# A change to a kernel

A Trainium2 kernel in raw Bass. Each change is traced through the code before it is run; then its result is given, and at the end why.

## The inputs

From the reference program:

~~~python
D_MODEL = 1024
BATCH = 1
SEQ = 512
DEPTH = 1
CTX_LEN = 256
GRID_W = 64
EXPAND = 2
D_INNER = EXPAND * D_MODEL
D_FOURIER = D_INNER // 4
FOURIER_GROUP = 64
N_FOURIER_GROUPS = D_FOURIER // FOURIER_GROUP
D_SSD = D_INNER - D_FOURIER
SSD_HEAD_DIM = 64
N_SSD_HEADS = D_SSD // SSD_HEAD_DIM
N_BC_GROUPS = 4
HEADS_PER_GROUP = N_SSD_HEADS // N_BC_GROUPS
D_STATE = 128
CONV_K = 3
CONV_CH = D_SSD + 2 * N_BC_GROUPS * D_STATE
CHUNK = 128
D_PROJ = 2 * D_FOURIER + D_SSD + CONV_CH + 2 * N_SSD_HEADS
PROJ_SPLITS = (D_FOURIER, 2 * D_FOURIER, 2 * D_FOURIER + D_SSD, 2 * D_FOURIER + D_SSD + CONV_CH)
EPS = 1e-6
DEPTH_2 = 2
HEAD_DIM = 64
HG_HEADS = 4
HG_WIDTH = HG_HEADS * HEAD_DIM
HG_CHUNK = 64
ATT_HEADS = 8
ATT_KV_HEADS = 2
ATT_WIDTH = ATT_HEADS * HEAD_DIM
ATT_KV_WIDTH = ATT_KV_HEADS * HEAD_DIM
WINDOW = 128
ROPE_THETA = 10000.0
SG_GROUPS = 4
SG_WIDTH = SG_GROUPS * HEAD_DIM
SG_CHUNK = 128
MIX_WIDTH = HG_WIDTH + ATT_WIDTH + SG_WIDTH
D_FF = 2816
N_NORMS = 8
def setup_inputs(seed=0):
    out = dict(first_inputs(seed))
    for name, value in second_inputs(seed + 1).items():
        if name != "x":
            out[name + "_2"] = value
    return out
def setup_inputs(seed=0):
    import zlib
    import numpy as np
    out = dict(_drawn_inputs(seed))
    spreads = {}
    factors = {'ctx': 8.0,
     'c_ctx': 8.0,
     'conv_b': 4.689,
     'd_skip': 4.04,
     'ssd_norm_w': 2.971,
     'b_fourier': 24.215,
     'attn_sinks_2': 8.0,
     'sg_ln_gain_2': 3.16,
     'hgrn_norm_gain_2': 3.584}
    for name, (base, spread) in spreads.items():
        noise = np.random.default_rng([zlib.crc32(name.encode()), seed]).standard_normal(out[name].shape)
        drawn = base * np.exp(spread * noise) if base else spread * noise
        out[name] = __import__('jax').numpy.asarray(drawn.astype(out[name].dtype))
    for name, factor in factors.items():
        out[name] = (out[name] * factor).astype(out[name].dtype)
    return out
~~~

## The kernel

This version passes the check below. Parts that the changes do not touch are left out, as marked.

~~~python
from contextlib import ExitStack
import numpy as np
import concourse.bass as bass
from concourse import mybir
F32 = mybir.dt.float32
F32R = mybir.dt.float32r
I32 = mybir.dt.int32
U8 = mybir.dt.uint8
ALU = mybir.AluOpType
ACT = mybir.ActivationFunctionType
AX = mybir.AxisListType
P = 128
# ... lines 13 to 25 left out
RING_STAGES = ("gu", "down", "out2", "gate", "proj")
UNIT = 8
DEPTH = 2
# ... lines 29 to 57 left out
for _layer in range(DEPTH):
    STREAM += [(("gu", _layer, 0), 2 * FT, KT), (("down", _layer, 0), KT, FT),
               (("in2", _layer), IN_T, KT), (("out2", _layer), KT, KT),
               (("gu", _layer, 1), 2 * FT, KT), (("down", _layer, 1), KT, FT),
               (("gate", _layer), KT, KT), (("proj", _layer), KT, PLE_T)]
WHOLE_UNITS = ADA_T * KT // UNIT
# ... lines 64 to 67 left out
def stream_plan(stages):
    first, tile, block, tiles = {}, {}, 0, 0
# ... lines 70 to 73 left out
    units = -(-block // UNIT)
    return first, tile, -(-units // SLOTS) * SLOTS
def accumulators(stages):
    bank, earlier, last, ring = [], [], {}, 0
    for name, n, _ in stages:
        if name[0] == "out2":
            ring = 0
        for m in range(n):
# ... lines 82 to 85 left out
            elif name[0] == "in2" and m == LEADS:
                bank.append(5)
            elif name == "out1":
# ... lines 89 to 103 left out
    def done(self, name, *keys, bank_of=None):
        s = self.sem(name)
        self.n[name] += 1
        for key in keys:
            assert (name, key) not in self.values, (name, key)
            self.values[name, key] = self.n[name]
        if bank_of is not None:
            self.freed[bank_of] = (name, self.n[name])
        return s, 1
    def after(self, name, key):
        if self.counted is None:
            return self.sem(name), 1
        return self.sem(name), self.counted[0][name, key]
# ... lines 117 to 128 left out
def fixed_tables():
# ... lines 130 to 144 left out
    for n, b in enumerate(LEVELS):
# ... lines 146 to 164 left out
def build(nc, a, out, counted, stages):
    first_block, first_tile, units = stream_plan(stages)
    acc_of, earlier = accumulators(stages)
    ctx = ExitStack()
    with ctx:
        ev = Events(nc, ctx, counted)
        done, after, bank_free = ev.done, ev.after, ev.bank_free
        base = -(-nc.sbuf_base // 32) * 32
        def at(name, offset, shape, dt=F32):
            return nc.alloc_sbuf_tensor_at(name, [P, *shape], dt, offset=base + offset)
        def loads(*names):
            return {n: ctx.enter_context(nc.semaphore(f"loaded_{n}")) for n in names}
        KB = 1024
        raw = at("raw", 0, [SLOTS, UNIT, P])
        whi = at("whi", 12 * KB, [SLOTS, UNIT, P], F32R)
        wlo = at("wlo", 24 * KB, [SLOTS, UNIT, P], F32R)
# ... lines 181 to 185 left out
        DYN = CONST + 15 * KB
# ... lines 187 to 193 left out
        par2 = at("par2", CONST + 6 * KB, [DEPTH, P2_COLS])
        lower = at("lower", CONST + 6 * KB + 640, [DEPTH, 2, 2])
# ... lines 196 to 207 left out
        MX = DYN + 39 * KB
        gate_b = at("gate_b", MX, [2, SEQ])
        key_k = at("key_k", MX + 4 * KB, [2, SEQ])
        diff = at("diff", MX + 8 * KB, [2, SEQ])
        q_dec = at("q_dec", MX + 12 * KB, [2, SEQ])
        k_dec = at("k_dec", MX + 16 * KB, [2, SEQ])
        hg_att = at("hg_att", MX + 20 * KB, [4, SEQ])
        k_tok = at("k_tok", MX + 28 * KB, [2, 4, P])
        v_tok = at("v_tok", MX + 32 * KB, [2, 4, P])
        state = at("state", MX + 36 * KB, [3, 2, P])
        tot = at("tot", MX + 48 * KB, [2, 4])
        e_tot = at("e_tot", MX + 48 * KB + 32, [2, 4])
# ... lines 220 to 230 stand in the diff
        ctx_raw = at("ctx_raw", DYN + 56 * KB, [KT, CTX])
        ctx_hi = at("ctx_hi", DYN + 40 * KB, [KT, CTX], F32R)
        ctx_lo = at("ctx_lo", DYN + 48 * KB, [KT, CTX], F32R)
        x_sq = at("x_sq", DYN, [KT, SEQ])
# ... lines 235 to 259 left out
        y_tok = [at(f"y_tok{g}", DYN + o * KB, [4, GC]) for g, o in enumerate((52, 58, 70, 24))]
# ... lines 261 to 280 left out
        ada_raw = [at(f"ada_raw{i}", o, [UNIT, P]) for i, o in
                   enumerate((36 * KB, 40 * KB, 44 * KB, DYN + 72 * KB, DYN + 76 * KB, DYN + 36 * KB, DYN + 88 * KB))]
        ada_hi = at("ada_hi", 48 * KB, [ADA_SPLIT, UNIT, P], F32R)
        ada_lo = at("ada_lo", 64 * KB, [ADA_SPLIT, UNIT, P], F32R)
# ... lines 285 to 288 left out
        join = at("join", DYN + 24 * KB + 192, [2])
        x_total = [inv_rms, sq_sum]
        ctx_total = at("ctx_total", DYN + 27 * KB, [CTX])
# ... lines 292 to 298 stand in the diff
        rot = table[:, C_ROT:C_ROT + P]
        banks = ctx.enter_context(nc.psum_tensor("banks", [P, 8, SEQ], F32))
        bank = [banks[:, i] for i in range(8)]
        acc = bank
        norm_bank = bank[4]
# ... lines 304 to 309 stand in the diff
        ctx_bank = [norm_bank, mix_bank[0]]
        raw_loaded = [ctx.enter_context(nc.semaphore(f"raw_loaded{i}")) for i in range(SLOTS)]
        ada_landed = [ctx.enter_context(nc.semaphore(f"ada_loaded{i}")) for i in range(ADA_SLOTS)]
        unit_split = ctx.enter_context(nc.semaphore("unit_split"))
        ld = loads("par1", "ctx", "dft_c", "dft_t", "x_again", "table", "masks", "par2", "pos", "h", *[f"mix{i}" for i in range(DEPTH)],
                   *[f"ple{i}" for i in range(DEPTH)])
# ... lines 316 to 324 left out
        def units_at(stage, m):
            return first_block[stage] // UNIT + m
# ... lines 327 to 344 left out
        def _(pool):
            unit_high = ev.sem("unit_high")
            split = [WHOLE_UNITS]
            def low_part(i):
                for s in (slice(n, n + 2) for n in range(0, UNIT, 2)):
# ... lines 350 to 357 left out
            def own_terms(g):
                pool.wait_ge(*after("cb_diag", ("x_own", g)))
                pool.tensor_tensor(y_tok[g][:, :, :].rearrange("p i (h f) -> p i h f", f=64),
                                   x_tok[:, :, g * GC:(g + 1) * GC].rearrange("p i (h f) -> p i h f", f=64),
                                   dt_tok[:, :, 6 * g:6 * g + 6].unsqueeze(3).broadcast_to([P, 4, 6, 64]), ALU.mult)\
# ... lines 363 to 375 left out
            for v in range(-6, HEADS):
                g, j = divmod(v + 6, 6)
                if g < GROUPS:
# ... lines 379 to 382 left out
                    elif j <= 4:
# ... lines 384 to 388 left out
            def low_rounds(upto):
                low_parts(min(upto, split[0] + (WHOLE_UNITS - split[0]) % SLOTS))
                begin, end = (split[0] - WHOLE_UNITS) // SLOTS, (upto - WHOLE_UNITS) // SLOTS
                if begin < end:
                    with pool.Fori(begin, end) as r:
                        for i in range(SLOTS):
                            pool.wait_ge(unit_high, r * SLOTS + (i + 1))
                            low_part(i).then_inc(unit_split, 1)
# ... lines 397 to 402 stand in the diff
        def mix1_hi(t):
            return xhi[:, t] if t < KT else mix_hi2[:, t - KT]
        def mix1_lo(t):
            return xlo[:, t] if t < KT else mix_lo2[:, t - KT]
        def units_to(q):
            layer, n = q
            return first_block[(("gu", layer, 0), ("in2", layer), ("gu", layer, 1), ("gate", layer))[n]] // UNIT
        @block.scalar
        def _(act):
# ... lines 412 to 421 left out
            def tile_ready(stage, m, k):
                used = (first_block[stage] + (m + 1) * k) // UNIT
# ... lines 424 to 437 left out
            def inverse_halves(key):
                for e in range(2):
                    dst = inv_rms[:, e * HALF:e * HALF + HALF]
                    act.wait_ge(*after("summed", (key, e)))
                    act.activation(dst, bank[4 + e][:, 0:HALF], ACT.Ln, scale=1.0 / D, bias=eps).then_inc(*done("log", (key, e)))
                    act.wait_ge(*after("log", (key, e)))
                    act.activation(inv_post[:, e], dst, ACT.Exp, scale=-0.5).then_inc(*done("inverse", (key, e)))
# ... lines 445 to 466 left out
            def inverse_root(*sums):
                for key, n, src, dst in sums:
                    act.wait_ge(*after("summed", key))
                    act.activation(dst, src, ACT.Ln, scale=1.0 / n, bias=eps).then_inc(*done("log", key))
                for key, n, src, dst in sums:
                    act.wait_ge(*after("log", key))
                    act.activation(dst, dst, ACT.Exp, scale=-0.5).then_inc(*done("inverse", key))
# ... lines 474 to 495 left out
            def hgrn_decays(layer, n):
# ... lines 497 to 499 left out
                act.activation(d[:, :, b:2 * b], d[:, :, b:2 * b], ACT.Exp)
                act.activation(d[:, :, 0:b], d[:, :, 0:b], ACT.Exp, scale=-1.0)\
                    .then_inc(*done("hg_exp", (layer, n)))
            def hgrn_chunk_decays(layer):
                act.wait_ge(*after("hg_diff", (layer, "end")))
                act.activation(diff[:, :, :], diff[:, :, :], ACT.Exp)
                act.activation(e_tot[:, :, :], tot[:, :, :], ACT.Exp)
                act.activation(gate_b[:, :, :], gate_b[:, :, :], ACT.Exp).then_inc(*done("hg_exp", (layer, "end")))
# ... lines 508 to 523 left out
            def attention_masks(layer):
                act.activation(ident_r[:], ident, ACT.Copy)
                act.activation(mask_r[:], table[:, C_AMASK:C_AMASK + 2 * P], ACT.Copy, scale=1.0 / SCALE)\
                    .then_inc(*done("att_exp", (layer, "mask")))
            def attention(layer):
                def value_tokens():
                    act.wait_ge(*after("att_vt", layer))
                    act.activation(va_tok[:, :, :], mix_bank[1][:].rearrange("p (n f) -> p n f", f=P), ACT.Copy)\
# ... lines 532 to 543 stand in the diff
                    k0 = 1 if i % 4 == 0 else 0
                    act.wait_ge(*after("att_turned", (layer, i)))
                    act.activation(probs_t[i % 2][:, :, k0:], turn_bank[i % 2][:].rearrange(
                        "p (e k f) -> p e k f", e=2, f=P)[:, :, k0:], ACT.Copy).then_inc(*done("att_pt", (layer, i)))
# ... lines 548 to 558 stand in the diff
                    elif i in (2, 3):
# ... lines 560 to 567 stand in the diff
                act.activation(z[:, 6:8], z[:, 6:8], ACT.Sigmoid).then_inc(*done("hg_act", ("hg_out_gate", layer)))
                log_and_exp()
            def gating_squares(layer):
                act.wait_ge(*after("sg_step", ("ln_x", layer)))
# ... lines 572 to 580 left out
            def first_block_act():
# ... lines 582 to 604 left out
                def modulated(k):
# ... lines 606 to 608 left out
                    act.activation(x_scaled[:, k], x_scaled[:, k], ACT.Identity, bias=mod[:, k, 0:1], scale=in_scale[:, k, 0:1])\
# ... lines 610 to 626 left out
                inverse_root(("ctx", D, mix_bank[0][:, 0:CTX], mix_bank[0][:, 0:CTX]))
# ... lines 628 to 647 left out
                for m in range(IN1A_T):
                    if m == 2:
                        rows_out(5)
                    elif m == 6:
# ... lines 652 to 656 left out
                    if m == DT0:
                        act.activation(dt_raw[:, 0:SEQ], acc[acc_of[t]][:], ACT.Identity, bias=par1[:, P1_DTB:P1_DTB + 1])\
                            .then_inc(*done("dt_raw", 0, bank_of=t))
                        act.activation(dt_raw[:, SEQ:], ctx_bank[0][:, 0:CTX], ACT.Identity,
                                       bias=par1[:, P1_DTB:P1_DTB + 1]).then_inc(*done("dt_raw", 1))
                    elif U0 <= m < ZF0:
                        act.activation(u_in[:, m - U0], acc[acc_of[t]][:], ACT.Copy).then_inc(*done("u", m - U0, bank_of=t))
                    elif m >= ZF0:
# ... lines 665 to 690 left out
                for n in range(2 * GROUPS):
                    g, d = divmod(n, 2)
                    if n == 6:
                        act.wait_ge(ld["masks"], 16 * (1 + 2 * (DT_ROWS // 16)))
                        act.activation(bias_rows[:, :, :], bias_pieces[:, :, :], ACT.Copy).then_inc(*done("dt_act", "bias"))
                    act.wait_ge(*after("state", n))
                    act.activation(h0[d][:, g * GC:(g + 1) * GC], bank[4 + n % 4][:, 0:GC], ACT.Copy).then_inc(*done("h0", n))
                for v in range(-6, HEADS):
# ... lines 699 to 720 left out
                    if v == 0:
                        act.wait_ge(*after("dt_step", ("dt_rows", 0)))
                        act.dma_start(pos[:].bitcast(I32), a["positions"].broadcast_to([P, SEQ])).then_inc(ld["pos"], 16)
# ... lines 724 to 752 left out
                for m in range(KT):
                    if m < OUT1_LEADS:
                        high_parts(first_block["out1"] // UNIT + OUT1_LEADS * MIX_T // UNIT + SLOTS - 1)
# ... lines 756 to 764 left out
            def conv_out(m):
# ... lines 766 to 768 left out
                if m >= C0:
                    act.activation(c_x[:, n], buf[:, 0:SEQ], ACT.Silu, bias=b).then_inc(*done("conv_out", m))
                elif m < XS0:
                    act.activation(b_x[:, n], buf[:, 0:SEQ], ACT.Silu, bias=b)
                    act.activation(buf[:, SEQ:], buf[:, SEQ:], ACT.Silu, bias=b).then_inc(*done("conv_out", m))
                else:
                    act.activation(buf[:, :], buf[:, :], ACT.Silu, bias=b).then_inc(*done("conv_out", m))
            def conv_tokens(m):
# ... lines 777 to 783 left out
                act.activation(tok[:, :, n * P:(n + 1) * P], mix_bank[1][:].rearrange("p (i f) -> p i f", f=P), ACT.Copy)
                dst = ctx_tokens[:, :, n * P:(n + 1) * P]
                act.activation(dst, mix_bank[2][:, 0:CTX].rearrange("p (i f) -> p i f", f=P), ACT.Copy)\
                    .then_inc(*done("conv_tok", m))
            def step_sizes_start():
# ... lines 789 to 791 left out
                act.activation(dt_small[:, 0:1], par1[:, P1_DTB + 1:P1_DTB + 2], ACT.Exp)
                act.activation(dt[1][:, :], dt[1][:, :], ACT.Exp, scale=-1.0).then_inc(*done("dt_act", "exp"))
            def step_sizes():
# ... lines 795 to 797 left out
                act.activation(dt[2][:, :], dt[2][:, :], ACT.Exp).then_inc(*done("dt_act", "weight"))
# ... lines 799 to 801 left out
                act.activation(dt_raw[:, 0:SEQ], cum[:, 0:SEQ], ACT.Exp).then_inc(*done("dt_act", "decay"))
# ... lines 803 to 848 left out
            def lower_bounds():
                act.wait_ge(*after("prepared", "logits"))
                act.activation(small[:, 8:12], small[:, 8:12], ACT.Exp).then_inc(*done("prepared_act", "logits"))
# ... lines 852 to 856 left out
            for layer in range(DEPTH):
                for s in range(4):
# ... lines 859 to 877 left out
                    elif s == 1:
# ... lines 879 to 907 left out
                        attention(layer)
                        y_out(("out2", layer), q, KT, y_dyn)
# ... lines 910 to 928 left out
        def _(v):
# ... lines 930 to 967 left out
            def mix_low(layer, t, src):
                v.wait_ge(*after("mix_high", (layer, t)))
                v.tensor_tensor(xlo[:, t], src, xhi[:, t].bitcast(F32), ALU.subtract)\
                    .then_inc(*done("mix_low", (layer, t)))
# ... lines 972 to 1000 left out
            def hgrn_diffs(layer, n):
# ... lines 1002 to 1004 left out
                v.tensor_tensor(dst, src, src[:, :, b - 1:b].broadcast_to([P, SEQ // b, 2 * b]), ALU.subtract)\
                    .then_inc(*done("hg_diff", (layer, n)))
            def hgrn_masked(layer, n):
# ... lines 1008 to 1012 left out
                m = masks[:, n].unsqueeze(1).broadcast_to([P, 4, P])
# ... lines 1014 to 1017 left out
            def hgrn_level(layer, n):
# ... lines 1019 to 1033 left out
                else:
                    v.tensor_tensor(diff[:, :, :].rearrange("p g (n f) -> p (g n) f", f=P),
                                    tot[:, :, :].rearrange("p g n -> p (g n)").unsqueeze(2).broadcast_to([P, 8, P]),
# ... lines 1037 to 1080 left out
                        .then_inc(*done("att_roped", ("att_rot_terms", (layer, i))))
                if 2 in parts:
                    v.wait_ge(*after("att_roped", ("att_rot_terms", (layer, i))))
                    v.tensor_tensor(zi, tmp[0][:], tmp[1][:], ALU.add).then_inc(*done("att_roped", (layer, i)))
# ... lines 1085 to 1096 stand in the diff
                        .then_inc(*done("att_shift", ("att_max2", (layer, i))))
# ... lines 1098 to 1116 stand in the diff
                        rotate(layer, 4, (i - 1,))
                    elif i in (4, 5, 7, 8):
                        hgrn_out(layer, i // 7, (i - 4) % 3)
                    elif i in (9, 11):
# ... lines 1121 to 1128 stand in the diff
                                       z[:, 10:12], ALU.mult, ALU.add).then_inc(*done("sg_step", ("ln_x", layer)))
            def gating_scale(layer):
                v.wait_ge(ld[f"mix{layer}"], 16)
                tri = table[:, C_TRI:C_TRI + P].unsqueeze(1).broadcast_to([P, 4, P])
# ... lines 1133 to 1138 left out
            def gating_out(layer):
                for g in range(2):
                    v.wait_ge(*after("sg_pe", ("sg_mixed", (layer, g))))
                    bias = mixpar[:, M2_SGB + g * P:M2_SGB + (g + 1) * P].unsqueeze(1).broadcast_to([P, 4, P])
                    v.tensor_tensor(z[:, 10 + g].rearrange("p (n f) -> p n f", f=P),
                                    acc[2 + g][:].rearrange("p (n f) -> p n f", f=P), bias, ALU.add)\
# ... lines 1145 to 1148 left out
            def prepare():
# ... lines 1150 to 1158 left out
                for l in range(DEPTH):
# ... lines 1160 to 1166 left out
                v.tensor_tensor(small[:, 8:12].rearrange("p (l g) -> p l g", l=2), small[:, 8:12].rearrange("p (l g) -> p l g", l=2),
                                small[:, 6:8].unsqueeze(1).broadcast_to([P, 2, 2]), ALU.mult).then_inc(*done("prepared", "probs"))
# ... lines 1169 to 1177 left out
                for l in range(DEPTH):
# ... lines 1179 to 1181 left out
            def prepare_angles():
# ... lines 1183 to 1194 left out
                for name, dst, turn in (("cos", cos_t, 0.25), ("sin", sin_t, 0.0)):
# ... lines 1196 to 1203 left out
                    for n, c in enumerate((c1, c2, c3)):
# ... lines 1205 to 1213 left out
            def first_block_dve():
# ... lines 1215 to 1223 left out
                def squares_added(key, dst, src):
                    v.wait_ge(*after("x_sq", key))
                    v.tensor_reduce(dst, src.rearrange("p k t -> p t k"), AX.X, ALU.add).then_inc(*done("x_added", key))
                def normed(key, dst, src, inverse):
                    n, t = src.shape[1:]
                    v.tensor_tensor(dst, src, inverse.unsqueeze(1).broadcast_to([P, n, t]), ALU.mult)\
                        .then_inc(*done("start_step", ("x_normed", key)))
                def modulation_half(e):
# ... lines 1232 to 1234 left out
                    v.tensor_tensor(mod[:, new], bank[TURNED][:, 2 * new.start:2 * new.stop].rearrange("p (m c) -> p m c", c=2),
                                    par1[:, P1_ADA + new.start:P1_ADA + new.stop].unsqueeze(2).broadcast_to([P, n, 2]), ALU.add)\
                        .then_inc(*done("start_step", ("mod", e)))
                    v.wait_ge(*after("start_step", ("mod", e)))
                    v.scalar_tensor_tensor(in_scale[:, k], mod[:, scales], 1.0,
                                           par1[:, P1_NORM + 4 * e:P1_NORM + 4 * e + 4].unsqueeze(2).broadcast_to([P, 4, 2]),
# ... lines 1241 to 1245 left out
                def in_low(k):
                    for c, (src, hi, lo) in enumerate(((x_scaled, xhi, xlo), (ctx_scaled, ctx_hi, ctx_lo))):
# ... lines 1248 to 1256 left out
                v.tensor_tensor(join[0:4], ident[0:4, 0:2], ident[0:4, 2:4], ALU.add).then_inc(*done("start_step", ("c_low", "join")))
# ... lines 1258 to 1265 left out
                normed("ctx", ctx_scaled[:, :, :], ctx_raw[:, :, :], mix_bank[0][:, 0:CTX])
# ... lines 1267 to 1285 left out
                for m in range(B0, U0):
                    if m == B0 + 5:
                        prepare()
                    if m == B0 + 2:
                        v.wait_ge(*after("mod_turned", "gate"))
                        v.tensor_tensor(mod[:, 2 * KT:], bank[6][:, 0:2 * KT].rearrange("p (m c) -> p m c", c=2),
                                        par1[:, P1_ADA + 2 * KT:P1_ADA + ADA_T].unsqueeze(2).broadcast_to([P, KT, 2]), ALU.add)\
# ... lines 1293 to 1304 left out
                for n in range(2 * GROUPS):
# ... lines 1306 to 1308 left out
                    v.tensor_tensor(ctx_weighted[n % 2][:, :, :].rearrange("p i (h f) -> p i h f", f=64),
                                    ctx_tok[:, :, g * GC:(g + 1) * GC].rearrange("p i (h f) -> p i h f", f=64),
                                    ctx_w_tok[:, :, d * HEADS + 6 * g:d * HEADS + 6 * g + 6].unsqueeze(3)
                                    .broadcast_to([P, 2, 6, 64]), ALU.mult).then_inc(*done("ctx_weighted", n))
# ... lines 1313 to 1317 left out
                v.wait_ge(*after("dt_act", "bias"))
# ... lines 1319 to 1451 left out
            def own_scale(g):
# ... lines 1453 to 1455 left out
                v.tensor_tensor(cbd, cbt[g % 2][:, :, :],
                                ident.unsqueeze(1).broadcast_to([P, 4, P]), ALU.mult).then_inc(*done("cb_diag", (g, 0)))
                v.wait_ge(*after("cb_diag", (g, 0)))
                v.tensor_reduce(dt_small[:, 0:4], cbd, AX.X, ALU.add).then_inc(*done("cb_diag", (g, 1)))
# ... lines 1460 to 1524 left out
            for layer in range(DEPTH):
                for s in range(4):
# ... lines 1527 to 1554 left out
                    elif s == 1:
# ... lines 1556 to 1582 left out
                        attention(layer)
# ... lines 1584 to 1611 left out
            boundary(before, y_dyn, "last", gains(DEPTH - 1, 7), None)
        @block.tensor
        def _(pe):
            def product(stage, tiles, k_tiles, hi, lo, source, key, after_first=None, leading=False, after_tile=None):
# ... lines 1616 to 1618 left out
                for ms, k in order:
                    x_h, x_l = (hi[:, k], lo[:, k]) if hi is not None else (mix1_hi(k), mix1_lo(k))
                    if leading and k == 0 and ms[0] == 0:
                        for e in range(2):
                            s = slice(e * HALF, e * HALF + HALF)
                            for m in ms:
# ... lines 1625 to 1632 left out
                                pe.matmul(acc[acc_of[t]][:, s], whi[:, u % SLOTS, i], x_h[:, s], start=(e == 0), stop=False,
                                          skip_group_check=True)
                                pe.matmul(acc[acc_of[t]][:, s], wlo[:, u % SLOTS, i], x_h[:, s], start=False, stop=False,
                                          skip_group_check=True)
                    for m in ms if not (leading and k == 0 and ms[0] == 0) else []:
# ... lines 1638 to 1646 left out
                        pe.matmul(acc[acc_of[t]][:], whi[:, u % SLOTS, i], x_h, start=(k == 0), stop=False, skip_group_check=split)
                        pe.matmul(acc[acc_of[t]][:], wlo[:, u % SLOTS, i], x_h, start=False, stop=False, skip_group_check=split)
                    if leading and m < leads and k == k_tiles - 1:
                        after_first()
                    for m in ms:
# ... lines 1652 to 1655 left out
                        mm = pe.matmul(acc[acc_of[t]][:], whi[:, u % SLOTS, i], x_l, start=False, stop=(k == k_tiles - 1),
                                       skip_group_check=leading and m < leads)
                        keys = [("unit", u)] if i == UNIT - 1 else []
# ... lines 1659 to 1665 left out
            def place(stage, m, k, k_tiles, leads):
                b = first_block[stage] + (k * leads + m if m < leads else m * k_tiles + k)
                return b // UNIT, b % UNIT
            def sum_features(key, last, dst=None, srcs=None, lhs=None):
                srcs = srcs or [sq_sum[:]]
                pe.wait_ge(*last)
                for n, s in enumerate(srcs):
# ... lines 1673 to 1675 left out
            def sum_squares(key, name, q):
# ... lines 1677 to 1679 left out
                else:
# ... lines 1681 to 1683 left out
                    for e, s in enumerate(halves):
                        pe.matmul(bank[4 + e][:, 0:HALF], ones, sq_sum[:, s], start=True, stop=False)
                    if by_product:
                        pe.wait_ge(*after(name, (q, KT - 2)))
                        for e, s in enumerate(halves):
                            pe.matmul(bank[4 + e][:, 0:HALF], ones, tmp[1 + (KT - 2) % 2][:, s], start=False, stop=False)
                    for e, s in enumerate(halves):
# ... lines 1691 to 1693 left out
            def turn(dst, src):
                for n in range(4):
                    mm = pe.transpose(dst[:, n * P:(n + 1) * P], src[:, n * P:(n + 1) * P], ident)
# ... lines 1697 to 1712 left out
            def hgrn_step(layer, m):
# ... lines 1714 to 1716 left out
                elif m == 5 + levels:
# ... lines 1718 to 1723 left out
                elif m == 6 + levels:
# ... lines 1725 to 1732 left out
                elif m == 7 + levels:
                    for g in range(2):
# ... lines 1735 to 1737 left out
                        for n in range(4):
                            cs = slice(n * P, (n + 1) * P)
                            if n:
                                pe.matmul(bank[6 + g][:, cs], state[:, n - 1, g], q_dec[:, g, cs], start=True,
                                          stop=False, skip_group_check=True)
                            for e in range(2):
                                s = slice(64 * e, 64 * e + 64)
                                mm = pe.matmul(bank[6 + g][s, cs], v_tok[:, g, n, s], hg_att[:, 2 * g + e, cs],
                                               start=(n == 0), stop=True, skip_group_check=True)
                        mm.then_inc(*done("hg_o", (layer, g)))
                elif m == 8 + levels:
# ... lines 1749 to 1751 left out
            def rotated(layer, i):
# ... lines 1753 to 1756 left out
                elif i == 3:
                    pe.wait_ge(*after("hg_act", ("hg_o_copied", (layer, 1))))
                elif i == 4:
                    pe.wait_ge(*after("att_vtok", layer))
                pe.matmul(rot_bank[i], rot, z[:, zi], start=True, stop=True).then_inc(*done("att_rot", (layer, i)))
            def attention(layer):
                def score(i):
# ... lines 1764 to 1787 stand in the diff
                        pe.wait_ge(*after("att_roped", (layer, 3)))
# ... lines 1789 to 1798 stand in the diff
                    pe.wait_ge(*after("att_pt", (layer, i)))
                    if n == 0 and t >= 2:
                        pe.wait_ge(*after("mix_low", (layer, 4 + t - 2)))
                    elif n == 0 and t == 1:
                        pe.wait_ge(*after("att_roped", (layer, 4)))
                    k0 = 1 if n == 0 else 0
                    for e in range(2):
                        s = slice(64 * e, 64 * e + 64)
                        for k in range(k0, 2):
                            mm = pe.matmul(mix_bank[t % 2][s, n * P:(n + 1) * P], va_tok[:, n - 1 + k, s],
                                           probs_t[i % 2][:, e, k], start=(k == k0), stop=(k == 1))
                    mm.then_inc(*done("att_o", (layer, "part", i), *([(layer, t)] if n == 3 else [])))
                score(0)
                hgrn_step(layer, IN_T - 1)
                pe.wait_ge(*after("hg_act", ("hg_o_copied", (layer, 0))))
                turn(mix_bank[1], z[:, 13]).then_inc(*done("att_vt", layer))
# ... lines 1815 to 1823 stand in the diff
                        values(i - 1)
            def gating_step(layer, m):
                if m == 12:
# ... lines 1827 to 1830 left out
                elif m == 13:
                    sum_features((layer, "ln"), after("sg_act", ("ln_sq", layer)), acc[3][:], [ln_sq[:, 0], ln_sq[:, 1]])
                elif m == 15:
# ... lines 1834 to 1837 left out
                elif m == 16:
# ... lines 1839 to 1847 left out
            def first_block_pe():
                pe.wait_ge(*after("start_step", ("c_low", 0)))
                def modulation(u):
                    n, k = divmod(2 * u, KT)
                    if u in ADA_SLOT:
                        pe.wait_ge(*after("ada_low", u))
                        for part in (ada_hi, ada_lo):
                            for i in range(2):
                                mm = pe.matmul(mod_bank[n][0:4, :], c_parts[:, k + i], part[:, ADA_SLOT[u], 4 * i:4 * i + 4],
                                               start=(k == 0 and i == 0 and part is ada_hi),
                                               stop=(k == KT - 2 and i == 1 and part is ada_lo), skip_group_check=True)
                    else:
                        pe.wait_ge(*ada_loaded(u))
                        for i in range(2):
                            mm = pe.matmul(mod_bank[n][0:2, :], c_silu[:, k + i], ada_raw[u % ADA_SLOTS][:, 4 * i:4 * i + 4],
                                           start=False, stop=(k == KT - 2 and i == 1), skip_group_check=True)
# ... lines 1864 to 1873 left out
                def turn_rows(n):
# ... lines 1875 to 1877 left out
                    for m in range(4 * n, 4 * n + 4):
# ... lines 1879 to 1881 left out
                        else:
                            c = m - 2 * KT
                            mm = pe.matmul(bank[6][:, 2 * c:2 * c + 2], gate_rows[0:2, c * P:(c + 1) * P], ident[0:2, 0:2],
# ... lines 1885 to 1893 left out
                sum_features("ctx", after("x_added", "ctx"), mix_bank[0][:, 0:CTX], [ctx_total[:]])
# ... lines 1895 to 1902 left out
                for m in range(ZF0):
# ... lines 1904 to 1907 left out
                    elif m == 2:
# ... lines 1909 to 1926 left out
            def rest_of_out():
                for m in range(OUT1_LEADS, KT):
# ... lines 1929 to 1931 left out
                    for k in range(MIX_T):
# ... lines 1933 to 1939 left out
                        keys = [("unit", u)] * (i == UNIT - 1) + [("out1", m)] * (k == MIX_T - 1)
# ... lines 1941 to 1951 left out
            def in_leads(turn_last):
                for k in range(KT):
                    for m in range(IN1A_LEADS):
# ... lines 1955 to 1968 left out
                        keys = [("unit", u)] * (i == UNIT - 1) + [("in1a", m)] * last
# ... lines 1970 to 1973 left out
            def in_tile(stage, m, with_ctx):
                t, u = first_tile[stage] + m, first_block[stage] // UNIT + m
# ... lines 1976 to 1992 left out
            def turn_conv(m):
# ... lines 1994 to 1996 left out
                turn(mix_bank[1], buf if m >= XS0 else b_x[:, m - B0])
                for i in range(2):
                    mm = pe.transpose(mix_bank[2][:, i * P:(i + 1) * P], buf[:, SEQ + i * P:SEQ + (i + 1) * P], ident)
# ... lines 2000 to 2011 left out
            def wave(j):
# ... lines 2013 to 2015 left out
                elif j == 2:
                    pe.wait_ge(*after("wave_act", ("wave_tok_out", 3)))
                for c, cols in enumerate((slice(0, HALF + 1), slice(HALF + 1, SEQ))):
                    for i in range(4):
                        mm = pe.matmul(bank[4 + j][:, cols], four_tok[:, j, i, c], dft_t[:, i, cols], start=(i == 0), stop=(i == 3),
                                       skip_group_check=True)
                mm.then_inc(*done("four", j))
            def turn_steps():
                pe.wait_ge(*after("dt_step", ("dt_weight", 0)))
                pe.wait_ge(*after("zf", 1))
                for i in range(6):
                    pe.transpose(bank[1][:, i * 64:(i + 1) * 64], dt[2][0:64, i * P:(i + 1) * P], ident[0:64, 0:64])
                pe.wait_ge(*after("dt_act", "decay"))
                for n, src in enumerate((dt_raw, dt[1])):
                    for i in range(4):
                        c = (4 * n + i) * 64
                        mm = pe.transpose(bank[2][:, c:c + 64], src[0:64, i * P:(i + 1) * P], ident[0:64, 0:64])
# ... lines 2033 to 2274 left out
~~~

## The check

Each version is built for the chip and then run in the instruction-level simulator with its race detector on. The run must end, and the outputs must be finite and agree with the reference within bounds. A version can fail by a data race, a semaphore race, a deadlock, NaN or inf, wrong values, a read of memory that it has not written, or a refusal by the build. The simulator fills memory that was never written with NaN and refuses most reads of bytes that still belong to an earlier tile.

## Change 1, to the kernel above

~~~diff
--- before.py
+++ after.py
@@ -220,11 +220,11 @@
         hg_o = at("hg_o", MX + 40 * KB, [2, SEQ])
         hg_inverse = at("hg_inverse", MX + 28 * KB, [2, SEQ])
         va_tok = at("va_tok", MX, [4, P])
-        scores = [at(f"scores{i}", MX + 2 * KB * (8 + i), [2, 2 * P]) for i in range(3)]
+        scores = [at(f"scores{i}", MX + o * KB, [2, 2 * P]) for i, o in enumerate((16, 18, 20, 24))]
         probs_t = [at(f"probs_t{i}", MX + 2 * KB * (3 + i), [2, 2, P]) for i in range(2)]
         mask_r = at("mask_r", MX + 22 * KB, [2 * P], F32R)
         ident_r = at("ident_r", MX + 23 * KB, [P], F32R)
-        stat = [at(f"stat{i}", MX + 14 * KB + 64 * i, [7, 2]) for i in range(3)]
+        stat = [at(f"stat{i}", MX + 14 * KB + 64 * i, [7, 2]) for i in range(4)]
         ln_sq = at("ln_sq", MX + 44 * KB, [2, SEQ])
         sg_tok = ln_sq[:, :, :].rearrange("p g (n f) -> p (g n) f", f=2 * P)
         sg_w = at("sg_w", SM, [4, P])
@@ -292,7 +292,6 @@
         ple_raw = at("ple_raw", DYN + 16 * KB, [PLE_T, SEQ])
         ple_hi = at("ple_hi", DYN + 20 * KB, [PLE_T, SEQ], F32R)
         ple_lo = at("ple_lo", DYN + 24 * KB, [PLE_T, SEQ], F32R)
-        diagonal = [at(f"diagonal{i}", DYN + 92 * KB + KB * i, [2, P]) for i in range(2)]
         ident = table[:, C_ID:C_ID + P]
         ones = table[:, C_ONE:C_ONE + P]
         blk64 = table[:, C_BLK:C_BLK + P]
@@ -304,6 +303,7 @@
         mix_bank = bank[5:]
         rot_bank = [bank[i] for i in (2, 7, 4, 7, 6)]
         turn_bank = [norm_bank, mix_bank[2]]
+        score_bank = [banks[:, i].rearrange("p (e w) -> p e w", e=2) for i in (2, 3, 0, 1)]
         inv_post = banks[:, 4:6, 0:HALF]
         y_normed = banks[:, 4:6, HALF:SEQ]
         mod_bank = [bank[i] for i in (0, 1, 2, 3, 6, 7)]
@@ -397,6 +397,17 @@
                     split[0] = WHOLE_UNITS + end * SLOTS
                 low_parts(upto)
             low_parts(WHOLE_UNITS + SLOTS * -(-(units_at("out1", 0) + 1 - WHOLE_UNITS) // SLOTS))
+            def attention(layer):
+                for i in range(16):
+                    w0, st = P if i % 4 == 0 else 0, stat[i % 4]
+                    pool.wait_ge(*after("att_probs", (layer, i)))
+                    for e in range(2):
+                        sc = scores[i % 4][:, e, w0:]
+                        pool.tensor_tensor(sc, sc, st[:, 6, e:e + 1].broadcast_to([P, 2 * P - w0]), ALU.mult)\
+                            .then_inc(*done("att_scaled", (layer, i, e)))
+            for layer in range(DEPTH):
+                low_rounds(first_block["out2", layer] // UNIT + 2)
+                attention(layer)
             low_rounds(units)
         def mix1(t):
             return zf[:, t] if t < FT4 else zs[:, t - FT4]
@@ -532,12 +543,12 @@
                         .then_inc(*done("att_vtok", layer))
                 def exps(i):
                     w0 = P if i % 4 == 0 else 0
-                    st, sc = stat[i % 3], scores[i % 3]
+                    st, sc = stat[i % 4], scores[i % 4]
                     act.wait_ge(*after("att_shift", (layer, i)))
-                    if i >= 3:
-                        act.wait_ge(*after("att_turned", (layer, i - 3)))
+                    if i >= 4:
+                        act.wait_ge(*after("att_turned", (layer, i - 4)))
                     for e in range(2):
-                        act.activation(sc[:, e, w0:], bank[2 - 2 * (i % 2) + e][:, w0:2 * P], ACT.Exp, bias=st[:, 1, e:e + 1],
+                        act.activation(sc[:, e, w0:], score_bank[i % 4][:, e, w0:], ACT.Exp, bias=st[:, 1, e:e + 1],
                                        scale=SCALE, accum_out=st[:, 3, e:e + 1])
                     act.activation(st[:, 4], st[:, 2], ACT.Exp).then_inc(*done("att_exp", (layer, i)))
                 def turned(i):
@@ -548,11 +559,11 @@
                 def heads_out(t):
                     act.wait_ge(*after("att_o", (layer, t)))
                     mix_high(layer, 4 + t, mix_bank[t % 2][:])
-                for i in range(16 + 2):
+                for i in range(16 + 3):
                     if i < 16:
                         exps(i)
-                    if 1 <= i <= 16:
-                        turned(i - 1)
+                    if 2 <= i <= 17:
+                        turned(i - 2)
                     if i == 0:
                         hgrn_norm(layer)
                         value_tokens()
@@ -560,8 +571,8 @@
                         gating_high(layer, i - 2)
                     elif i in (7, 10):
                         hgrn_high(layer, (i - 7) // 3)
-                    if i >= 5 and (i - 5) % 4 == 0:
-                        heads_out((i - 5) // 4)
+                    if i >= 6 and (i - 6) % 4 == 0:
+                        heads_out((i - 6) // 4)
             def gating_gelu(layer):
                 act.wait_ge(*after("z", (layer, 11)))
                 act.activation(z[:, 8:12], z[:, 8:12], ACT.Gelu_apprx_tanh).then_inc(*done("sg_act", ("gelu", layer)))
@@ -1085,12 +1096,12 @@
             def attention(layer):
                 def shifts(i):
                     t, w0 = i // 4, P if i % 4 == 0 else 0
-                    st = stat[i % 3]
+                    st = stat[i % 4]
                     sink = par2[:, layer, P2_SINK + 2 * t:P2_SINK + 2 * t + 2]
                     v.wait_ge(*after("att_scores", (layer, i)))
-                    if i >= 3:
-                        v.wait_ge(*after("att_turned", (layer, i - 3)))
-                    v.tensor_reduce(st[:, 0], banks[:, 2 - 2 * (i % 2):4 - 2 * (i % 2), w0:2 * P], AX.X, ALU.max)\
+                    if i >= 4:
+                        v.wait_ge(*after("att_turned", (layer, i - 4)))
+                    v.tensor_reduce(st[:, 0], score_bank[i % 4][:, :, w0:], AX.X, ALU.max)\
                         .then_inc(*done("att_shift", ("att_max", (layer, i))))
                     v.wait_ge(*after("att_shift", ("att_max", (layer, i))))
                     v.scalar_tensor_tensor(st[:, 1], st[:, 0], -SCALE, sink, ALU.mult, ALU.min)\
@@ -1098,19 +1109,16 @@
                     v.wait_ge(*after("att_shift", ("att_max2", (layer, i))))
                     v.tensor_tensor(st[:, 2], st[:, 1], sink, ALU.subtract).then_inc(*done("att_shift", (layer, i)))
                 def probabilities(i):
-                    st = stat[i % 3]
+                    st = stat[i % 4]
                     v.wait_ge(*after("att_exp", (layer, i)))
                     v.tensor_tensor(st[:, 5], st[:, 3], st[:, 4], ALU.add).then_inc(*done("att_probs", ("att_den", (layer, i))))
                     v.wait_ge(*after("att_probs", ("att_den", (layer, i))))
                     v.reciprocal(st[:, 6], st[:, 5]).then_inc(*done("att_probs", (layer, i)))
-                    v.wait_ge(*after("att_probs", (layer, i)))
-                    v.tensor_tensor(diagonal[i % 2][:, :, :], ident.unsqueeze(1).broadcast_to([P, 2, P]),
-                                    st[:, 6].unsqueeze(2).broadcast_to([P, 2, P]), ALU.mult).then_inc(*done("att_scaled", (layer, i)))
-                for i in range(16 + 3):
+                for i in range(16 + 4):
                     if i < 16:
                         shifts(i)
-                    if 1 <= i <= 16:
-                        probabilities(i - 1)
+                    if 2 <= i <= 17:
+                        probabilities(i - 2)
                     if i == 0:
                         rotate(layer, 3)
                     elif i < 4:
@@ -1121,8 +1129,8 @@
                         mix_low(layer, (i - 5) // 2, z[:, 8 + (i - 9) // 2])
                     elif i in (12, 13):
                         mix_low(layer, i - 12, hg_o[:, i - 12])
-                    if i >= 6 and (i - 6) % 4 == 0:
-                        mix_low(layer, 4 + (i - 6) // 4, mix_bank[(i - 6) // 4 % 2][:])
+                    if i >= 7 and (i - 7) % 4 == 0:
+                        mix_low(layer, 4 + (i - 7) // 4, mix_bank[(i - 7) // 4 % 2][:])
             def gating_center(layer):
                 v.wait_ge(*after("sg_pe", ("ln_mean", layer)))
                 v.scalar_tensor_tensor(z[:, 10:12], acc[2][:].unsqueeze(1).broadcast_to([P, 2, SEQ]), -1.0 / (2 * P),
@@ -1764,24 +1772,23 @@
                     t, n = divmod(i, 4)
                     if n == 0:
                         pe.wait_ge(*after("att_roped", (layer, t + 1)))
-                    if i >= 2:
-                        pe.wait_ge(*after("att_exp", (layer, i - 2)))
+                    if i >= 4:
+                        pe.wait_ge(*after("att_exp", (layer, i - 4)))
                     elif i == 0:
                         pe.wait_ge(*after("att_exp", (layer, "mask")))
                         pe.wait_ge(*after("mix_out", (layer, 3)))
-                    else:
+                    elif i == 2:
                         pe.wait_ge(*after("z", (layer, IN_T - 1)))
                     w0 = P if n == 0 else 0
-                    b = 2 - 2 * (i % 2)
+                    dst = score_bank[i % 4]
                     for e in range(2):
                         s = slice(64 * e, 64 * e + 64)
-                        pe.matmul(bank[b + e][:, w0:2 * P], z[s, 14 + t, n * P:(n + 1) * P],
-                                  z[s, 12, (n - 1) * P + w0:(n + 1) * P], start=True, stop=False)
+                        pe.matmul(dst[:, e, w0:], z[s, 14 + t, n * P:(n + 1) * P],
+                                  z[s, 12, (n - 1) * P + w0:(n + 1) * P], start=True, stop=False, skip_group_check=True)
                     for e in range(2):
-                        mm = pe.matmul(bank[b + e][:, w0:2 * P], ident_r[:], mask_r[:, w0:2 * P], start=False, stop=True)
+                        mm = pe.matmul(dst[:, e, w0:], ident_r[:], mask_r[:, w0:2 * P], start=False, stop=True, skip_group_check=True)
                     mm.then_inc(*done("att_scores", (layer, i)))
                 def turn_probs(i):
-                    pe.wait_ge(*after("att_scaled", (layer, i)))
                     if i == 0:
                         pe.wait_ge(*after("inverse", (layer, "hg", 1)))
                     elif i == 1:
@@ -1789,10 +1796,10 @@
                     if i >= 2:
                         pe.wait_ge(*after("att_pt", (layer, i - 2)))
                     for e in range(2):
+                        pe.wait_ge(*after("att_scaled", (layer, i, e)))
                         for k in range(1 if i % 4 == 0 else 0, 2):
                             c = (2 * e + k) * P
-                            mm = pe.matmul(turn_bank[i % 2][:, c:c + P], scores[i % 3][:, e, k * P:(k + 1) * P], diagonal[i % 2][:, e],
-                                           start=True, stop=True)
+                            mm = pe.transpose(turn_bank[i % 2][:, c:c + P], scores[i % 4][:, e, k * P:(k + 1) * P], ident)
                     mm.then_inc(*done("att_turned", (layer, i)))
                 def values(i):
                     t, n = divmod(i, 4)
@@ -1815,9 +1822,10 @@
                 rotated(layer, 3)
                 score(1)
                 rotated(layer, 4)
+                score(2)
                 for i in range(16 + 1):
-                    if i + 2 < 16:
-                        score(i + 2)
+                    if i + 3 < 16:
+                        score(i + 3)
                     if i < 16:
                         turn_probs(i)
                     if i:
~~~

### Trace

1. The hunks, in order.
 - `scores` grows to four tiles at MX+16, 18, 20 and 24 KB, and `stat` to four.
 - The `diagonal` tiles go.
 - `score_bank` is added: banks 2, 3, 0, 1, each viewed as `[P, 2, 256]`, so both heads e share one bank.
 - Pool gains `attention(layer)`, scaling `scores` in place by `st[:, 6]`, between `low_rounds` calls.
 - ACT: slots mod 4, `turned` one trip later, `heads_out` one trip later.
 - DVE: slots mod 4, `probabilities` one trip later, no diagonal multiply, `mix_low` one trip later.
 - PE: `score` runs three ahead, writes `score_bank[i % 4]` with `skip_group_check=True`; `turn_probs` uses transposes and waits per e.

2. SBUF bytes. A scores tile is 2·256·4 = 2 KB. The tiles cover MX+16..22 and MX+24..26 KB. `mask_r` is 22..23 and `ident_r` is 23..23.5, so nothing overlaps there. Does tile 3 hit live `hg_att` (MX+20..28)? Its last printed readers are the "hg_o" matmuls of step 7 + levels. `exps(3)` waits on "att_shift" 3, which waits on "att_scores" 3. `score(3)` is issued in the PE loop, after `hgrn_step(layer, IN_T - 1)`. The Trainium skill's TensorE page says matmuls start and complete in program order, so those reads are over. `stat[3]` is at MX+14 KB+192, 56 bytes, inside `q_dec`, whose readers include the same hg_o matmuls. It is first written by `shifts(3)`, behind the same wait. Both close.

3. Pool's data. `pool.wait_ge(*after("att_probs", (layer, i)))` is met by the reciprocal, which follows `v.wait_ge(*after("att_exp", (layer, i)))`. The scores and `st[:, 6]` are therefore written. The operands are all SBUF fp32, legal for GpSimd. The e = 0 and e = 1 instructions touch separate columns, so neither depends on the other. For i = 0, w0 = 128 and each reads 128 columns, the same ones `exps(0)` wrote. PE waits on (layer, i, e) before each head's transposes. Reuse: `exps(4)` and `shifts(4)` wait on "att_turned" 0, which follows both scalings. "att_scaled" has Pool as its only printed producer now. No race appears here.

4. Does Pool stall the weight stream? Before attention it splits units below `first_block["out2", layer] // UNIT + 2`; afterwards it resumes in the next `low_rounds`. PE attention uses no weight units in printed lines. The ACT lines deciding when unit_high reaches out2 + 1 are left out, so this stays unsettled rather than a finding.

5. Can the four queues lock?
 - Start: PE issues score 0, 1, 2, then at i = 0 `score(3)`, then waits on scaled 0. DVE trip 0 and 1 do shifts 0 and 1, trip 2 does shifts 2 then probabilities 0; scores 0 to 2 are out. Pool scales 0 and PE proceeds.
 - i = 1: `score(4)` waits on exp 0, met already. `turn_probs(1)` needs DVE trip 3, which needs score 3, issued.
 - Middle, i = 8: `score(11)` waits on exp 7. `turn_probs(8)` needs DVE trip 10: scores 10 issued at PE trip 7, turned 6 done, exp 8 at ACT trip 8. ACT trip 7 ends with `turned(5)`, already supplied. `values(8)` in trip 9 waits on mix_low tile 4, done by DVE trip 7 after ACT trip 6, which needs att_o 0 from PE trip 4.
 - Last: ACT trip 18 handles heads_out 3 and DVE trip 19 handles mix_low 7; ranges 19 and 20 reach them. Probabilities 15 falls in DVE trip 17. No cycle in the printed lines.

6. Bank release. `score(0)` takes bank 2 and `score(1)` bank 3; both lie behind the wait for ("mix_out", 3) in `score(0)`. `score(2)` takes bank 0 and `score(3)` bank 1; the first waits for ("z", IN_T - 1), and the second follows on the same queue. These are the same two waits that guarded pairs 2, 3 and 0, 1. `score(4)` returns to bank 2 after exp 0, which is its last reader; the max read came before the exp. Rotations 3 and 4 use banks 7 and 6. This closes.

7. What do the accumulation flags do inside the shared bank? For i = 1 (w0 = 0, bank 3), four matmuls run in order:
 - e = 0, `z[0:64, ...]`, columns 0..255, `start=True`: all bits of bank 3 are cleared, columns 0..255 written, their bits set.
 - e = 1, columns 256..511, `start=True`: the bits are cleared again.
 - `pe.matmul(dst[:, e, w0:], ident_r[:], mask_r[:, w0:2 * P], start=False, stop=True, ...)` for e = 0.
 - The same for e = 1.
 The Trainium skill's PSUM page says a `first_mm` matmul clears the bits of the whole 2 KiB bank over the quadrants it writes, whichever bytes it writes. The output covers 128 partitions, so all four quadrants. After the second matmul columns 0..255 have clear bits, with the q·k data still there. The third matmul has no start, finds clear bits and overwrites. Head 0 keeps only the mask product; q·k is lost. Head 1 has its bits set and accumulates correctly.

8. Is that reading of start consistent with the surrounding code? The leading product writes two column halves of one accumulator with `start=(e == 0)`: half 1 has no start and relies on half 0's start to clear its bits. A clear limited to the written columns would leave half 1 stale. In `hgrn_step`, each cs group that opens with start is complete before the next opens, so nothing is lost there. The old score code had `bank[b + e]`, one bank per head, so its two starts were independent. The new `skip_group_check=True` changes no flag on the matmuls.

9. The same order occurs for every i from 0 to 15 in both layers; with i = 0 (w0 = 128) columns 128..255 are hit. Head 0 of each pair gets a softmax over mask and sink alone: near uniform over the allowed window. Values stay finite, since the max, shift and exp work on the same finite bank contents and the sink term enters the denominator.

10. A second point: e = 0 contracts partitions 0..63 and e = 1 contracts 64..127, two row tiles now writing one bank back to back. The PSUM page warns that such writes, when simultaneous, collide; previously they went to different banks. This hazard depends on overlap and on its detection, while step 7 holds for any timing.

11. `turn_probs`: each transpose fills a separate 128-column block and nothing accumulates, so clears do no harm. It reads `scores[i % 4]` already divided, which equals the former product with the diagonal. For i % 4 = 0 the k = 0 block is skipped on PE and by `k0` on ACT. Closes.

12. Weighing: slots, waits and queues hold as far as printed. The certain fault is the second `start=True` erasing head 0's written bits, so the mask overwrites its scores, giving wrong attention for half the heads in both layers. A row-tile bank conflict is a possible earlier report, ranked below. The forecast is finite but wrong output.

Verdict before the run: it gives wrong values (chance of passing: 5 in 100).

### Result

The version failed with a data race.

~~~text
PsumBankConflict: PSUM bank conflict (core 0): PE WRITE(banks) and the earlier PE WRITE(banks) both use PSUM bank 2, partitions 0-31, and nothing orders them: the earlier instruction is PE instruction #4664 and engine PE is only synchronized with PE instructions through #4638. PSUM collision: two Tensor Engine matmuls from different row tiles (stationary operands at SBUF partitions 0 and 64, tiling mode 64x128) write the same PSUM bank quadrant (partitions 0-127 and 0-127) without ordering. The PE array runs different row tiles of one tiling mode concurrently; on trn2 this is NRT error 1004 (PSUM_COLLISION) at 4 or more fp32 columns per matmul and silently wrong sums at 1-2 columns.
Prior Instruction I-12955 :  PE Matmult wait:S[mix_out]>=2 out=[dt.float32@banks_set+1152:[[4096, 128], [1, 128]]] in=[dt.float32@z_76_set+6144:[[9216, 64], [1, 128]], dt.float32@z_76_set+7168:[[9216, 64], [1, 128]]] start_tensor_calc=True stop_tensor_calc=False tile_size=(64, 128) tile_position=(0, 0) 
Current Instruction I-12956 :  PE Matmult out=[dt.float32@banks_set+1408:[[4096, 128], [1, 128]]] in=[dt.float32@z_76_set+595968:[[9216, 64], [1, 128]], dt.float32@z_76_set+596992:[[9216, 64], [1, 128]]] start_tensor_calc=True stop_tensor_calc=False tile_size=(64, 128) tile_position=(64, 0) 
~~~

## Trying a fix

Step 10 found this. I-12955 at `tile_position` (0, 0) and I-12956 at (64, 0) are the two heads' q·k matmuls into bank 2, unordered. A repair must complete head 0's group, mask included, before head 1 starts; that also cures the lost product of step 7.

~~~diff
--- before.py
+++ after.py
@@ -1786,6 +1786,8 @@
                         pe.matmul(dst[:, e, w0:], z[s, 14 + t, n * P:(n + 1) * P],
                                   z[s, 12, (n - 1) * P + w0:(n + 1) * P], start=True, stop=False, skip_group_check=True)
-                    for e in range(2):
                         mm = pe.matmul(dst[:, e, w0:], ident_r[:], mask_r[:, w0:2 * P], start=False, stop=True, skip_group_check=True)
+                        if e == 0:
+                            mm.then_inc(*done("att_scores", ("head0", (layer, i))))
+                            pe.wait_ge(*after("att_scores", ("head0", (layer, i))))
                     mm.then_inc(*done("att_scores", (layer, i)))
                 def turn_probs(i):
~~~

The wait on head 0's mask matmul orders the two row tiles, and head 1's `start=True` then clears only bits of a finished group. The added increment has its own key, so `Events` renumbers every wait on "att_scores", and the wait depends only on an instruction already issued. The chief remaining risk is what the early error hid: Pool's `low_rounds` before `attention` may depend on left-out ACT work and lock. That is less likely than a pass. Chance of passing: 72 in 100.

The patched version passed the check.

The run confirms that the check accepts the repaired order; the patched version was not run on a chip. The patch cures the fault: head 0's scores and mask finish before head 1 writes the bank. It keeps the four score slots and Pool's scaling, and gives up the overlap of the two heads' q·k matmuls. The wait and the reordering were tested together, so neither is proven alone. The "must" in the try is too strict: separate banks would also keep the row tiles apart, and so would a wait on head 0's q·k matmul alone, with head 1's q·k then issued with `start=False` onto the bits that head 0's start cleared. The latter form was not run. No other printed place needs it.

## Why change 1 failed

The deciding rule is in the message and on the Trainium skill's PSUM page: two TensorE writes from different row tiles of one tiling mode into one bank × quadrant collide when they overlap in time, so something must order them. In-order matmul starts and completions do not keep them apart. Before the change `bank[b + e]` gave each head its own bank.

A chip would be harmed: the skill measured error 1004 at four or more fp32 columns, and here there are 128.

The trace in hindsight. Step 10 named the real cause, then ranked it below step 7: "This hazard depends on overlap and on its detection, while step 7 holds for any timing". It assumed that overlap needed luck. With `s = slice(64 * e, 64 * e + 64)` and no wait between the two matmuls, the order is missing on every trip, and the check reports it at the second matmul, before the mask matmuls on which step 7 depends. Step 12 repeated the ranking.

Step 7's bit argument agrees with the PSUM page, but no run reached its wrong values. The patched version removes that fault too, since head 0's mask is added before head 1's `start=True`. Step 9's "near uniform over the allowed window" was likewise not run.

Step 6 checked only when other readers and writers released the banks, not the pair inside one bank, so its "This closes" was too wide. In step 5, "ACT trip 7 ends with `turned(5)`" is not exact: `hgrn_high(layer, 0)` follows in that trip. This has no bearing on the failure.

To carry over. When PSUM outputs are repacked so that matmuls from different row tiles of one tiling mode, here those contracting partitions 0..63 and 64..127, write the same bank × quadrant, check first that a wait on completion or an explicit drain orders them: program order on TensorE does not prevent the collision. Then check what each `start=True` clears in that bank.
